# A change to a kernel

A Trainium2 kernel in Tile. Each change is traced through the code before it is run; then its result is given, and at the end why.

## The inputs

From the reference program:

~~~python
D_MODEL = 1024
BATCH = 1
SEQ = 2048
DEPTH = 2
DEC_BATCH = 1
DEC_SEQ = 256
PAST_LEN = 128
N_MIXERS = 2
N_ATTN_LAYERS = (DEPTH + 1) // 2
N_MLSTM_LAYERS = DEPTH // 2
ATTN_HEADS = 16
ATTN_KV_HEADS = 4
ATTN_GROUP = ATTN_HEADS // ATTN_KV_HEADS
ATTN_HEAD_DIM = D_MODEL // ATTN_HEADS
ATTN_WIDTH = ATTN_HEADS * ATTN_HEAD_DIM
ATTN_KV_WIDTH = ATTN_KV_HEADS * ATTN_HEAD_DIM
ATTN_IN = 2 * ATTN_WIDTH + 2 * ATTN_KV_WIDTH
WINDOW = 128
BLOCK = 128
ROPE_THETA = 10000.0
MLSTM_HEADS = 4
MLSTM_V_DIM = D_MODEL // MLSTM_HEADS
MLSTM_QK_DIM = MLSTM_V_DIM // 2
MLSTM_WIDTH = MLSTM_HEADS * MLSTM_V_DIM
MLSTM_QK_WIDTH = MLSTM_HEADS * MLSTM_QK_DIM
MLSTM_N_GATES = 4 * MLSTM_HEADS
MLSTM_IN = 2 * MLSTM_QK_WIDTH + 3 * MLSTM_WIDTH + MLSTM_N_GATES
CHUNK = 64
EPS = 1e-6
NEG_INIT = -1e30
kernel_name = 'hybrid_swa_mlstm_bidir_encoder'
_drawn_inputs = setup_inputs
def setup_inputs(seed: int = 0) -> dict:
    key = jax.random.key(seed)
    ks = jax.random.split(key, 14)
    f32 = jnp.float32
    x_prompt = jax.random.normal(ks[0], (BATCH, SEQ, D_MODEL), f32)
    x_sample = jax.random.normal(ks[1], (DEC_BATCH, DEC_SEQ, D_MODEL), f32)
    norm_g = 1.0 + 0.02 * jax.random.normal(ks[2], (DEPTH, D_MODEL), f32)
    attn_w_in = jax.random.normal(ks[3], (N_ATTN_LAYERS, D_MODEL, ATTN_IN), f32) * D_MODEL ** -0.5
    attn_sink = 0.5 * jax.random.normal(ks[4], (N_ATTN_LAYERS, ATTN_HEADS), f32)
    attn_w_out = jax.random.normal(ks[5], (N_ATTN_LAYERS, ATTN_WIDTH, D_MODEL), f32) * ATTN_WIDTH ** -0.5
    mlstm_w_in = jax.random.normal(ks[6], (N_MLSTM_LAYERS, D_MODEL, MLSTM_IN), f32) * D_MODEL ** -0.5
    ig_bias = 0.1 * jax.random.normal(ks[7], (N_MLSTM_LAYERS, 2, MLSTM_HEADS), f32)
    fg_bias = jnp.linspace(3.0, 6.0, MLSTM_HEADS, dtype=f32)[None, None, :] + 0.1 * jax.random.normal(ks[8], (N_MLSTM_LAYERS, 2, MLSTM_HEADS), f32)
    mlstm_gate_bias = jnp.stack([ig_bias[:, 0], fg_bias[:, 0], ig_bias[:, 1], fg_bias[:, 1]], axis=1).reshape(N_MLSTM_LAYERS, MLSTM_N_GATES)
    mlstm_head_norm = 1.0 + 0.02 * jax.random.normal(ks[9], (N_MLSTM_LAYERS, MLSTM_WIDTH), f32)
    mlstm_w_out = jax.random.normal(ks[10], (N_MLSTM_LAYERS, MLSTM_WIDTH, D_MODEL), f32) * MLSTM_WIDTH ** -0.5
    final_norm_g = 1.0 + 0.02 * jax.random.normal(ks[11], (D_MODEL,), f32)
    return {'x_prompt': x_prompt, 'x_sample': x_sample, 'norm_g': norm_g,
            'attn_w_in': attn_w_in, 'attn_sink': attn_sink, 'attn_w_out': attn_w_out,
            'mlstm_w_in': mlstm_w_in, 'mlstm_gate_bias': mlstm_gate_bias,
            'mlstm_head_norm': mlstm_head_norm, 'mlstm_w_out': mlstm_w_out,
            'final_norm_g': final_norm_g}
def setup_inputs(seed=0):
    import zlib
    import numpy as np
    out = dict(_drawn_inputs(seed))
    spreads = {}
    factors = {'norm_g': 2.82, 'attn_sink': 64.0, 'mlstm_head_norm': 25.545, 'final_norm_g': 7.992}
    for name, (base, spread) in spreads.items():
        noise = np.random.default_rng([zlib.crc32(name.encode()), seed]).standard_normal(out[name].shape)
        drawn = base * np.exp(spread * noise) if base else spread * noise
        out[name] = __import__('jax').numpy.asarray(drawn.astype(out[name].dtype))
    for name, factor in factors.items():
        out[name] = (out[name] * factor).astype(out[name].dtype)
    return out
~~~

## The kernel

This version passes the check below. Parts that the changes do not touch are left out, as marked.

~~~python
# ... lines 1 to 4 stand in the diff
import concourse.bass as bass
import concourse.tile as tile
from concourse import mybir
from concourse.masks import make_identity
F32 = mybir.dt.float32
F32R = mybir.dt.float32r
BF16 = mybir.dt.bfloat16
AF = mybir.ActivationFunctionType
ALU = mybir.AluOpType
AX = mybir.AxisListType
PSUM = bass.MemoryType.PSUM
DRAM = bass.MemoryType.DRAM
D = 1024
KT = D // 128
SEQ, DEC = 2048, 256
NT = (SEQ + DEC) // 128
SEGS = [(0, SEQ // 128), (SEQ // 128, NT)]
HEADS, KVH, HD = 16, 4, 64
GRP = HEADS // KVH
MH, DQK, DV = 4, 128, 256
VW = DV + 2
EPS = 1e-6
NEG = -1e30
MASKED = -1e30
UW = 528
# ... lines 30 to 36 stand in the diff
AORDER = "fffssssfsffffppsvppv"
AORDER1 = "fffssssfsffffppsvppv"
# ... lines 39 to 50 stand in the diff
        if s[0] <= t < s[1]:
            return s
class Trunk:
    def __init__(self, nc, tc, ctx, a):
        self.nc, self.tc, self.ctx, self.a = nc, tc, ctx, a
        cp = self.cp = ctx.enter_context(tc.tile_pool(name="const", bufs=1))
        self.dp = ctx.enter_context(tc.tile_pool(name="dram", bufs=1, space=DRAM))
        self.ident = cp.tile([128, 128], F32, tag="ident", name="ident")
# ... lines 59 to 64 left out
        self.scr = cp.tile([128, 1024], F32, tag="scr", name="scr")
        cut = lambda c, n: self.scr[:, c:c + n]
        self.gates = cut(0, NT * 16).rearrange("p (t n) -> p t n", t=NT)
        self.gbias = cut(NT * 16, 16)
# ... lines 69 to 75 stand in the diff
        self.xring, self.nx = self.slots(self.xp, NXA), 0
# ... lines 77 to 83 stand in the diff
        self.Cb = dt("Cb", [128, MH, VW])
        self.rows = self.dp.tile([2, 2, NT * MH, 128], F32, tag="rows", name="rows")
    def stage(self, src, tag="rawx", bufs=None, pool=None):
        n = src.shape[-1]
        raw = (pool or self.sp).tile([128, UW], F32, tag=tag, name=tag, bufs=bufs or NRX)
        self.nc.sync.dma_start(raw[:, :n], src)
        return raw[:, :n]
    def split(self, src, eng=None):
        nc = self.nc
        pool, *kw = self.xring[self.nx % len(self.xring)]
        self.nx += 1
        hi, lo = (pool.tile([128, 512], F32R, name=n, **k) for n, k in zip(("xhi", "xlo"), kw))
        nc.scalar.copy(hi[:], src)
        (eng or nc.vector).tensor_sub(lo[:], src, hi[:].bitcast(F32))
# ... lines 98 to 143 stand in the diff
            xh, xl = xs[kt]
            wh, wl, n = wb[kt]
            nc.tensor.matmul(o[:, :n], xh, wh, start=kt == 0, stop=False)
            nc.tensor.matmul(o[:, :n], xh, wl, start=False, stop=False)
            nc.tensor.matmul(o[:, :n], xl, wh, start=False, stop=kt == KT - 1)
    def rms(self, pool, src, out, n=D):
        nc = self.nc
        junk = pool.tile([128, 512], BF16, tag="junk", name="junk", bufs=1)
        ss = pool.tile([128, n // 512], F32, tag="ss", name="ss", bufs=2)
        for i in range(n // 512):
            nc.scalar.activation(junk[:], src[i], AF.Square, accum_out=ss[:, i:i + 1])
        for i in range(1, n // 512):
            nc.vector.tensor_add(ss[:, 0:1], ss[:, 0:1], ss[:, i:i + 1])
        nc.vector.tensor_scalar(ss[:, 0:1], ss[:, 0:1], 1.0 / n, EPS, ALU.mult, ALU.add)
        nc.gpsimd.tensor_tensor(out, ss[:, 0:1], self.epst[:, 0:1], ALU.pow)
    def attn_core(self):
        nc, tc, a = self.nc, self.tc, self.a
        with ExitStack() as st:
            pe = st.enter_context(tc.tile_pool(name="a1e", bufs=2, reuse_waits="tile"))
            p = st.enter_context(tc.tile_pool(name="a1", bufs=2, reuse_waits="tile"))
            pq = st.enter_context(tc.tile_pool(name="a1tq", bufs=1, space=PSUM, reuse_waits="tile"))
            ps = st.enter_context(tc.tile_pool(name="a1ps", bufs=1, space=PSUM, reuse_waits="tile"))
            one = st.enter_context(tc.tile_pool(name="a1c", bufs=1, reuse_waits="tile"))
# ... lines 167 to 188 left out
                t12 = pe.tile([128, 2, 4, HD], F32, tag="t2", name="kt", bufs=1)
                t1, t2 = t12[:, 0], t12[:, 1]
                kd = pe.tile([128, 4, 2, HD], F32, tag="t1", name="kd", bufs=2)
# ... lines 192 to 201 left out
            def q(t, hf, xs, cs):
                pj = self.pj()
# ... lines 204 to 206 left out
                t1 = pe.tile([128, 8, HD], F32, tag="t1", name="t1", bufs=2)
                t2 = pe.tile([128, 8, HD], F32, tag="t2", name="t2", bufs=1)
                self.rot(pj[:].rearrange("p (h d) -> p h d", d=HD), t1[:], t2[:], cs, 8)
                nc.gpsimd.tensor_add(t1[:], t1[:], t2[:])
                pt = pq.tile([128, 4, 128], F32, tag="tq", name="pqt")
# ... lines 212 to 214 left out
                nc.scalar.copy(Q[0:64, 0], pt[0:64])
                nc.scalar.copy(Q[64:128, 1], pt[64:128])
                nc.vector.tensor_sub(Q[64:128, 0], pt[0:64], Q[0:64, 0].bitcast(F32))
                nc.vector.tensor_sub(Q[0:64, 1], pt[64:128], Q[64:128, 1].bitcast(F32))
                QS[t, hf] = Q
                yield
            X, CS = {}, {}
# ... lines 222 to 227 stand in the diff
            nc.sync.dma_start(mask[:], a["mask"])
# ... lines 229 to 235 stand in the diff
                sl = sorted(b % 3 for b in kbs)
                vof = {b % 3: Vr[b] for b in kbs}
                nk = len(sl)
                step = sl[1] - sl[0]
                win = slice(sl[0], sl[-1] + 1, step)
                Ss, PTs = {}, {}
                def scores():
                    for g in range(KVH):
# ... lines 244 to 259 left out
                        nm = p.tile([128, 4], F32, tag="nm", name="nm", bufs=3)
# ... lines 261 to 264 left out
                        rs = p.tile([128, 4], F32, tag="rs", name="rs", bufs=3)
# ... lines 266 to 276 left out
                            tp = ps.tile([128, 4, 128], F32, tag="tr", name="ptp", bufs=2)
# ... lines 278 to 284 left out
                def values():
                    for P in range(2):
                        o = ps.tile([128, 512], F32, tag="o", name="o", bufs=1)
                        for j in range(nk):
                            for gg in range(2):
                                g = 2 * P + gg
                                nc.tensor.matmul(o[gg * 64:(gg + 1) * 64, :], vof[sl[j]][:, g * HD:(g + 1) * HD],
                                                 PTs[g][j][:], start=j == 0, stop=j == nk - 1)
                        ob = self.scr[:, P * 512:(P + 1) * 512]
                        nc.scalar.copy(ob, o[:])
                        nc.sync.dma_start(self.oT[t][:, P * 512:(P + 1) * 512], ob)
                        yield
# ... lines 297 to 305 left out
            for g in zip(front(0), front(1)):
                pass
            for t in range(NT):
                gens = dict(zip("spv", core(t)))
                gens["f"] = front(t + 2) if t + 2 < NT else iter(())
                for k in AORDER1 if t == NT - 3 else AORDER2 if t > NT - 3 else AORDER:
                    next(gens[k], None)
# ... lines 313 to 438 stand in the diff
        with ExitStack() as st:
            p = st.enter_context(tc.tile_pool(name="gt", bufs=1, side="right", reuse_waits="tile"))
            ps = self.gps
            tri = p.tile([128, 2, 128], F32, tag="tri", name="tri")
# ... lines 443 to 480 left out
            nxt = p.tile([1, 2, NT, MH], F32, tag="nxt", name="nxt")
# ... lines 482 to 521 left out
    def parts(self, p, src, nm, bufs=1, raw=()):
        nc = self.nc
        lo = p.tile([128, MH, VW], F32R, tag=nm, name=nm, bufs=bufs)
        hi = p.tile([128, MH, VW], F32R, tag=nm + "h", name=nm + "h", bufs=bufs)
# ... lines 526 to 531 left out
    def weighted_k(self, p, t, d, raw=()):
        nc = self.nc
        k = self.stage(self.k[t][:].rearrange("p h d -> p (h d)"), *raw).rearrange("p (h d) -> p h d", h=MH)
        lo = p.tile([128, MH, DQK], F32R, tag="kl", name="kl", bufs=1)
        hi = p.tile([128, MH, DQK], F32R, tag="kh", name="kh", bufs=1)
        nc.gpsimd.tensor_mul(k, k, self.w[:, d, t, :].unsqueeze(2).to_broadcast([128, MH, DQK]))
        nc.scalar.copy(hi[:], k)
        nc.vector.tensor_sub(lo[:], k, hi[:].bitcast(F32))
        return hi, lo
    def state_update(self, ps, d, t, kw, v, C, Cout, first, heads=range(MH), bufs=2):
        nc = self.nc
        for h in heads:
            cu = ps.tile([128, VW], F32, tag="cu", name="cu", bufs=bufs)
            for i, (ik, iv) in enumerate(((0, 0), (0, 1), (1, 0))):
                nc.tensor.matmul(cu[:], kw[ik][:, h, :], v[iv][:, h, :], start=i == 0, stop=i == 2)
            if first:
                nc.scalar.copy(Cout[:, h, :], cu[:])
            else:
                nc.vector.scalar_tensor_tensor(Cout[:, h, :], C[:, h, :], self.spm[:, d, t, h:h + 1], cu[:], ALU.mult, ALU.add)
    def mlstm_gates_states(self):
# ... lines 552 to 561 stand in the diff
                s0, s1 = seg_of(t)
                if t < s1 - 1:
                    nc.sync.dma_start(self.Cb[t][:], prev[:])
# ... lines 565 to 608 stand in the diff
            pool = lambda n, **k: st.enter_context(tc.tile_pool(name=n, bufs=2, reuse_waits="tile", **k))
            TRP, TRT = self.sps, "s"
            py, pm, pv, p, pe = pool("b3y", side="right"), pool("b3m"), pool("b3v"), pool("b3"), self.early
            ps = pool("b3ps", space=PSUM)
            cm = py.tile([128, 2, 128], F32, tag="cm", name="cm", bufs=1)
# ... lines 614 to 618 left out
            W, H, R = {}, {}, {}
            def weights(t):
                s0, s1 = seg_of(t)
                qT = (p if t % 2 else pe).tile([128, MH, 128], F32, tag="qT", name="qT", bufs=1)
                nc.sync.dma_start(qT[:], self.qT[t][:])
                kT = (p if t % 2 else pe).tile([128, MH, 128], F32, tag="kT", name="kT", bufs=1)
# ... lines 625 to 652 left out
            def core(t):
                s0, s1 = seg_of(t)
# ... lines 655 to 659 left out
                for h in range(MH):
# ... lines 661 to 668 left out
                    den = num[:, :, DV]
                    nc.vector.scalar_tensor_tensor(r[:], den, -1.0, self.em[:, :, t, h], ALU.mult, ALU.max)
                    nc.vector.tensor_tensor(r[:], r[:], den, ALU.max)
                    nc.vector.reciprocal(r[:], r[:])
                    nc.scalar.mul(hh[:, h], num[:, 0, :DV], r[:, 0:1])
                    nc.vector.scalar_tensor_tensor(hh[:, h], num[:, 1, :DV], r[:, 1:2], hh[:, h], ALU.mult, ALU.add)
                    nc.scalar.activation(junk[:], hh[:, h], AF.Square, accum_out=ss[:, h:h + 1])
# ... lines 676 to 686 stand in the diff
                yield
            def update(t):
                s0, s1 = seg_of(t)
                if t == s1 - 1:
                    state[t + 1] = None
                    return
                kw = self.weighted_k(py, t, 0, () if t < KX else ("raww", NRW))
                yield
                C = p.tile([128, MH, VW], F32, tag="C", name="C", bufs=2)
                state[t + 1] = C
                for h in range(MH):
                    self.state_update(ps, 0, t, kw, W[t][3], state[t], C, t == s0, [h], 1)
                    yield
            def back(t):
                hh = H[t][:].rearrange("p h d -> p (h d)")
                xs = []
                for b in range(2):
                    tp = TRP.tile([128, 4, 128], F32, tag=TRT, name="tr", bufs=1)
# ... lines 705 to 711 left out
                for b in range(2):
                    po = self.pj()
                    for qt in range(4):
                        self.project(po, xs, w[b], range(qt * 2, qt * 2 + 2))
                        if qt == 3:
                            nc.vector.tensor_add(x[b], x[b], po[:])
                        yield
                rs = p.tile([128, 1], F32, tag="rs", name="rs", bufs=2)
                self.rms(p, x, rs[:])
                for b in range(2):
                    cols = slice(b * 512, (b + 1) * 512)
# ... lines 723 to 738 stand in the diff
                        pass
    def run(self, y):
# ... lines 741 to 761 stand in the diff
        nc.vector.tensor_mul(t1, src, cs[:, 0:1, :].to_broadcast([128, nh, HD]))
        hh = HD // 2
        nc.vector.tensor_mul(t2.rearrange("p h (a d) -> p h a d", a=2),
                             src.rearrange("p h (a d) -> p h a d", a=2)[:, :, ::-1, :],
                             cs[:, 1:2, :].rearrange("p o (a d) -> p o a d", a=2).to_broadcast([128, nh, 2, hh]))
# ... lines 767 to 775 left out
def host_inputs(inp):
    f = np.float32
    x = np.concatenate([np.asarray(inp["x_prompt"])[0], np.asarray(inp["x_sample"])[0]], 0)
    xT = np.ascontiguousarray(x.reshape(NT, 128, KT, 128).transpose(0, 3, 2, 1)).reshape(NT, 128, D)
# ... lines 780 to 809 left out
    d["final_g"] = np.ascontiguousarray(np.asarray(inp["final_norm_g"])).reshape(1, D)
    d["tri"] = np.ascontiguousarray(np.stack([a_ <= c_, a_ >= c_], 1).astype(f))
    d["causal"] = np.ascontiguousarray(np.where(np.stack([a_ <= c_, a_ >= c_], 1), 0.0, MASKED).astype(f))
    import ml_dtypes
    d["mask"] = m.astype(ml_dtypes.bfloat16)
    return d
# ... lines 816 to 822 stand in the diff
    with tile.TileContext(nc, schedule_with_timeline_sim=True) as tc:
        with ExitStack() as ctx:
            Trunk(nc, tc, ctx, a).run(y)
    r = run_bass_kernel_spmd(nc, [arrays], core_ids=[0]).results[0]["y"]
    return r[None, :SEQ], r[None, SEQ:]
~~~

## The check

Each version is built for the chip and then run in the instruction-level simulator with its race detector on. The run must end, and the outputs must be finite and agree with the reference within bounds. A version can fail by a data race, a semaphore race, a deadlock, NaN or inf, wrong values, a read of memory that it has not written, or a refusal by the build. The simulator fills memory that was never written with NaN and refuses most reads of bytes that still belong to an earlier tile. Tile gives a tile its slot at its first write; tiles of one tag take their slots in the order in which the code first writes them, while other ready work may be reordered; a deadlock over slots is found when the kernel is built.

## Change 1, to the kernel above

~~~diff
--- before.py
+++ after.py
@@ -1,4 +1,5 @@
 import math
+from collections import deque
 from contextlib import ExitStack
 from itertools import product
 import numpy as np
@@ -30,7 +31,13 @@
 NRW = 4
 NRX = 3
 NXA = 4
-NXB = 0
+NXM = 4
+NRM = 3
+NRV = 3
+NWX = 8
+XOPS = ("a11", "s2", "a12", "s3", "s1", "a22", "s4")
+WOPS = ("b11", "t2", "b21", "t3", "t1", "t4", "b22")
+PAIRS = [(t, t + 1) for t in range(0, NT, 2)]
 NSM = 11
 NPT = 3
 SPT = 18
@@ -39,12 +46,8 @@
 AORDER2 = "ssppsspvpv"
 KX, WL = 0, 0
 PH3, PL3 = (), ()
-PH1, PL1 = (1, 5), (4,)
-LASTB = (0, 1, 2, 3)
 EA, ES, EQ = 2, 18, 0
 ORDER = "cubwbubccucbcbuwubbbbbbw"
-PHI = (1, 3, 5, 7)
-PLO = (2, 6)
 STARTS = ((0, 0, 0), (2, 1, 0), (3, 0, 1), (5, 1, 1))
 def seg_of(t):
     for s in SEGS:
@@ -69,7 +72,8 @@
         for i, n in enumerate(("b", "u", "w", "spm", "em")):
             setattr(self, n, cut(NT * 16 + 16 + i * 2 * NT * MH, 2 * NT * MH).rearrange("p (d t h) -> p d t h", d=2, t=NT))
         self.den = cp.tile([128, NT, 2, 4, 2], F32, tag="den", name="den")
-        self.wp = ctx.enter_context(tc.tile_pool(name="w", bufs=16))
+        self.wp = ctx.enter_context(tc.tile_pool(name="w", bufs=1))
+        self.free = deque((self.wp, f"w{i}") for i in range(16))
         self.sp = ctx.enter_context(tc.tile_pool(name="stage", bufs=1))
         self.xp = ctx.enter_context(tc.tile_pool(name="xparts", bufs=NXA))
         self.slots = lambda pool, n: [(pool, {"tag": "xhi"}, {"tag": "xlo"})] * n
@@ -77,7 +81,7 @@
         self.oT = [self.dp.tile([128, D], F32, tag=f"oT{t}", name=f"oT{t}") for t in range(NT)]
         self.x2 = [self.dp.tile([128, D], F32, tag=f"x2_{t}", name=f"x2_{t}") for t in range(NT)]
         dt = lambda n, sh: [self.dp.tile(sh, F32, tag=f"{n}{t}", name=f"{n}{t}") for t in range(NT)]
-        self.xn2T = dt("xn2T", [128, D])
+        self.xn2T, self.hgT = dt("xn2T", [128, D]), dt("hgT", [128, D])
         self.qT, self.kT = dt("qT", [128, MH, 128]), dt("kT", [128, MH, 128])
         self.k, self.v = dt("k", [128, MH, DQK]), dt("v", [128, MH, VW])
         self.go = dt("go", [128, D])
@@ -98,46 +102,173 @@
         return [(hi[:, j * 128:(j + 1) * 128], lo[:, j * 128:(j + 1) * 128]) for j in range(4)]
     def load_x(self, src, eng=None):
         return sum((self.split(self.stage(src[:, h * 512:(h + 1) * 512]), eng) for h in range(2)), [])
-    def load_w(self, src, units, g=None, first=0, pool_hi=(), pool_lo=(), before={}):
+    def slot(self):
+        pool, tag = self.free.popleft()
+        lo = pool.tile([128, 512], F32R, tag=tag + "l", name="wlo", bufs=1)
+        hi = pool.tile([128, 512], F32R, tag=tag + "h", name="whi", bufs=1)
+        self.taken.append((pool, tag))
+        return hi, lo
+    def load_w(self, src, units, g=None, pool_hi=(), pool_lo=(), before={}):
         nc = self.nc
         w = []
         c0 = 0
-        for i, widths in enumerate(units, first):
+        for widths in units:
             n = sum(widths)
-            pool = self.wp if i < 2 else (self.wy if i == 2 else self.wx)
             blocks = [[] for _ in widths]
             for kt in range(KT):
                 if kt in before:
                     fn, *args = before[kt]
                     fn(*args)
-                uw = UW if i == 3 else 512
-                lo = pool.tile([128, uw], F32R, tag="wl", name="wlo")
-                hi = pool.tile([128, uw], F32R, tag="wh", name="whi")
                 raw = self.stage(src[kt * 128:(kt + 1) * 128, c0:c0 + n], "raww", NRW)
                 gk = None if g is None else g[:, kt:kt + 1]
-                if kt in pool_lo:
-                    if g is not None:
-                        nc.gpsimd.tensor_scalar(raw, raw, gk, 1.0, ALU.mult, ALU.mult)
-                    nc.scalar.copy(hi[:, :n], raw)
-                    nc.gpsimd.tensor_sub(lo[:, :n], raw, hi[:, :n].bitcast(F32))
-                else:
-                    if kt in pool_hi:
-                        nc.gpsimd.tensor_scalar(hi[:, :n], raw, 1.0 if g is None else gk, 1.0, ALU.mult, ALU.mult)
-                    elif g is None:
-                        nc.scalar.copy(hi[:, :n], raw)
-                    else:
-                        nc.scalar.activation(hi[:, :n], raw, AF.Copy, scale=gk)
-                    if g is None:
-                        nc.vector.tensor_sub(lo[:, :n], raw, hi[:, :n].bitcast(F32))
-                    else:
-                        nc.vector.scalar_tensor_tensor(lo[:, :n], raw, gk, hi[:, :n].bitcast(F32), ALU.mult, ALU.subtract)
                 c = 0
                 for j, wd in enumerate(widths):
-                    blocks[j].append((hi[:, c:c + wd], lo[:, c:c + wd], wd))
+                    hi, lo = (x[:, :wd] for x in self.slot())
+                    r = raw[:, c:c + wd]
+                    if kt in pool_lo:
+                        if g is not None:
+                            nc.gpsimd.tensor_scalar(r, r, gk, 1.0, ALU.mult, ALU.mult)
+                        nc.scalar.copy(hi, r)
+                        nc.gpsimd.tensor_sub(lo, r, hi.bitcast(F32))
+                    else:
+                        if kt in pool_hi:
+                            nc.gpsimd.tensor_scalar(hi, r, 1.0 if g is None else gk, 1.0, ALU.mult, ALU.mult)
+                        elif g is None:
+                            nc.scalar.copy(hi, r)
+                        else:
+                            nc.scalar.activation(hi, r, AF.Copy, scale=gk)
+                        if g is None:
+                            nc.vector.tensor_sub(lo, r, hi.bitcast(F32))
+                        else:
+                            nc.vector.scalar_tensor_tensor(lo, r, gk, hi.bitcast(F32), ALU.mult, ALU.subtract)
+                    blocks[j].append((hi, lo, wd))
                     c += wd
             w += blocks
             c0 += n
         return w
+    def release(self):
+        self.free.extend(self.taken)
+        self.taken = []
+    def winograd_w(self, src, c0, g=None):
+        nc = self.nc
+        W = {k: [None] * 4 for k in WOPS}
+        at = {}
+        def load(i, row, col):
+            kt = row * 4 + i
+            raw = self.raw(self.wraws)
+            nc.sync.dma_start(raw, src[kt * 128:(kt + 1) * 128, c0 + col * 512:c0 + (col + 1) * 512])
+            if g is not None:
+                nc.scalar.mul(raw, raw, g[:, kt:kt + 1])
+            return raw
+        def part(op, i, raw):
+            hi, lo = self.slot()
+            at[op, i] = self.taken[-1]
+            nc.scalar.copy(hi[:], raw)
+            nc.vector.tensor_sub(lo[:], raw, hi[:].bitcast(F32))
+            W[op][i] = hi[:], lo[:], 512
+        for i in range(4):
+            part("b11", i, load(i, 0, 0))
+        for i in range(4):
+            t1, b12, b22, b21 = load(i, 0, 0), load(i, 0, 1), load(i, 1, 1), load(i, 1, 0)
+            t2 = self.raw(self.wraws)
+            nc.gpsimd.tensor_sub(t1, b12, t1)
+            nc.gpsimd.tensor_sub(t2, b22, t1)
+            part("t2", i, t2)
+            part("b21", i, b21)
+            nc.gpsimd.tensor_sub(b12, b22, b12)
+            part("t3", i, b12)
+            part("t1", i, t1)
+            nc.gpsimd.tensor_sub(b21, b21, t2)
+            part("t4", i, b21)
+            part("b22", i, b22)
+        self.taken = [at[op, i] for op in WOPS for i in range(4)]
+        return W
+    def raw(self, ring=None):
+        ring = ring or self.raws
+        pool, tag, bufs = ring[0]
+        ring.rotate(-1)
+        return pool.tile([128, UW], F32, tag=tag, name=tag, bufs=bufs)[:, :512]
+    def winograd_x(self, s0, s1, X):
+        nc = self.nc
+        def load(s, h):
+            r = self.raw()
+            nc.sync.dma_start(r, s[:, h * 512:(h + 1) * 512])
+            return r
+        a11 = load(s0, 0)
+        X["a11"] = self.split(a11)
+        yield
+        a21, a22 = load(s1, 0), load(s1, 1)
+        x1, x2 = self.raw(), self.raw()
+        nc.gpsimd.tensor_add(x1, a21, a22)
+        nc.gpsimd.tensor_sub(x2, x1, a11)
+        X["s2"] = self.split(x2)
+        yield
+        a12 = load(s0, 1)
+        X["a12"] = self.split(a12)
+        yield
+        nc.gpsimd.tensor_sub(a21, a11, a21)
+        X["s3"] = self.split(a21)
+        yield
+        X["s1"] = self.split(x1)
+        yield
+        nc.gpsimd.tensor_sub(a12, a12, x2)
+        X["a22"] = self.split(a22)
+        yield
+        X["s4"] = self.split(a12)
+        yield
+    def half_product(self, o, xs, ws, more=False):
+        nc = self.nc
+        for i, ((xh, xl), (wh, wl, _)) in enumerate(zip(xs, ws)):
+            nc.tensor.matmul(o, xh, wh, start=i == 0 and not more, stop=False, skip_group_check=more)
+            nc.tensor.matmul(o, xh, wl, start=False, stop=False, skip_group_check=more)
+            nc.tensor.matmul(o, xl, wh, start=False, stop=i == 3, skip_group_check=more)
+    def winograd(self, pair, X, W, use, side):
+        nc = self.nc
+        t0, t1 = pair
+        u = lambda: self.mid.tile([128, 512], F32, tag="u", name="u", bufs=3)[:]
+        a, b = self.pj(), self.pj()
+        self.half_product(a[:], X["a11"], W["b11"])
+        u1, u2, u3 = u(), u(), u()
+        nc.scalar.copy(u1, a[:])
+        side()
+        self.half_product(b[:], X["s2"], W["t2"])
+        nc.vector.tensor_add(u2, u1, b[:])
+        side()
+        self.half_product(a[:], X["a12"], W["b21"], True)
+        use(t0, 0, a[:], None)
+        side()
+        c = self.cdp.tile([128, 512], F32, tag="cd", name="c", bufs=2)
+        self.half_product(c[:], X["s3"], W["t3"])
+        nc.vector.tensor_add(u3, u2, c[:])
+        side()
+        d = self.cdp.tile([128, 512], F32, tag="cd", name="d", bufs=2)
+        self.half_product(d[:], X["s1"], W["t1"])
+        use(t1, 1, d[:], u3)
+        side()
+        self.half_product(c[:], X["a22"], W["t4"], True)
+        use(t1, 0, c[:], u2)
+        side()
+        self.half_product(d[:], X["s4"], W["b22"], True)
+        use(t0, 1, d[:], u2)
+        side()
+    def winograd_pass(self, xT, W, use, done=None, following=None, first=None):
+        X = first
+        if X is None:
+            X = {}
+            for _ in self.winograd_x(xT[0], xT[1], X):
+                pass
+        for n, pair in enumerate(PAIRS):
+            nxt = {}
+            after = (xT[pair[0] + 2], xT[pair[1] + 2]) if n + 1 < len(PAIRS) else following
+            gen = self.winograd_x(*after, nxt) if after else iter(())
+            self.winograd(pair, X, W, use, lambda: next(gen, None))
+            for _ in gen:
+                pass
+            if done:
+                done(n, pair)
+            X = nxt
+        self.release()
+        return X
     def project(self, o, xs, wb, kts=range(KT)):
         nc = self.nc
         for kt in kts:
@@ -222,6 +353,7 @@
             X[0], X[1] = [], []
             def half(t, h):
                 X[t] += self.split(self.stage(a["xT"][t][:, h * 512:(h + 1) * 512]), nc.gpsimd if h else nc.vector)
+            self.taken = []
             w = self.load_w(a["w_qkv"], [[512]], self.g[:, 0], before={k: (half, t, h) for k, t, h in STARTS})
             CS[0] = scales(0)
             CS[1] = scales(1)
@@ -229,7 +361,8 @@
             nc.sync.dma_start(nsink[:], a["sink"].to_broadcast([128, HEADS]))
             nc.vector.tensor_copy(sink[:], nsink[:])
             nc.vector.tensor_scalar_mul(nsink[:], nsink[:], -1.0)
-            w += self.load_w(a["w_qkv"][:, 512:], [[512]] * 2, self.g[:, 0], first=1)
+            w += self.load_w(a["w_qkv"][:, 512:], [[512]] * 2, self.g[:, 0])
+            self.release()
             def core(t):
                 s0, s1 = seg_of(t)
                 kbs = [b for b in (t - 1, t, t + 1) if s0 <= b < s1]
@@ -313,126 +446,105 @@
                 for g in gens.values():
                     for _ in g:
                         pass
-    def attn_out(self):
+    def attn_gate(self):
         nc, tc, a = self.nc, self.tc, self.a
         with ExitStack() as st:
-            pg = st.enter_context(tc.tile_pool(name="a2g", bufs=4, reuse_waits="tile"))
             p = st.enter_context(tc.tile_pool(name="a2", bufs=2, reuse_waits="tile"))
-            pt = st.enter_context(tc.tile_pool(name="a2tr", bufs=1, space=PSUM, reuse_waits="tile"))
-            ps = st.enter_context(tc.tile_pool(name="a2ps", bufs=1, space=PSUM, reuse_waits="tile"))
-            G = {}
-            X, HG = {}, {}
-            def load(t):
-                X[t] = self.load_x(a["xT"][t])
-            def zgate(t, b):
-                pz = self.pj()
-                self.project(pz, X[t], wz[b])
+            pt = st.enter_context(tc.tile_pool(name="a2tr", bufs=2, space=PSUM, reuse_waits="tile"))
+            xT = [a["xT"][t] for t in range(NT)]
+            def use(t, b, o, u):
                 rs = self.rstd[:, t:t + 1]
-                gt = pg.tile([128, 512], F32, tag="G", name="G")
-                nc.scalar.activation(gt[:], pz[:], AF.Sigmoid, scale=rs)
-                nc.vector.scalar_tensor_tensor(gt[:], pz[:], rs, gt[:], ALU.mult, ALU.mult)
+                if u is not None:
+                    s = p.tile([128, 512], F32, tag="s", name="s", bufs=2)[:]
+                    nc.vector.tensor_add(s, o, u)
+                    o = s
+                gt = p.tile([128, 512], F32, tag="G", name="G", bufs=3)
+                nc.scalar.activation(gt[:], o, AF.Sigmoid, scale=rs)
+                nc.vector.scalar_tensor_tensor(gt[:], o, rs, gt[:], ALU.mult, ALU.mult)
                 gh = gt[:].rearrange("p (h d) -> p h d", d=HD)
                 nc.gpsimd.tensor_mul(gh, gh, self.den[:, t, b].rearrange("p c g -> p (c g)").unsqueeze(2).to_broadcast([128, 8, HD]))
-                G[t, b] = gt
-            def gated(t):
-                HG[t] = []
+                oT = p.tile([128, 512], F32, tag="oT", name="oT", bufs=4)
+                nc.sync.dma_start(oT[:], self.oT[t][:, b * 512:(b + 1) * 512])
+                tp = pt.tile([128, 4, 128], F32, tag="tr", name="tr")
+                for j in range(4):
+                    nc.tensor.transpose(tp[:, j, :], gt[:, j * 128:(j + 1) * 128], self.ident[:])
+                nc.vector.tensor_mul(oT[:], oT[:], tp[:].rearrange("p c q -> p (c q)"))
+                nc.sync.dma_start(self.hgT[t][:, b * 512:(b + 1) * 512], oT[:])
+            W = self.winograd_w(a["w_z"], 0, self.g[:, 0])
+            return self.winograd_pass(xT, W, use, following=self.hgT[:2])
+    def attn_out(self, first):
+        nc, tc, a = self.nc, self.tc, self.a
+        with ExitStack() as st:
+            p = st.enter_context(tc.tile_pool(name="a3", bufs=2, reuse_waits="tile"))
+            ps = st.enter_context(tc.tile_pool(name="a3ps", bufs=2, space=PSUM, reuse_waits="tile"))
+            xs = {}
+            def use(t, b, o, u):
+                x = p.tile([128, 512], F32, tag="x", name="x", bufs=6)[:]
+                cols = slice(b * 512, (b + 1) * 512)
+                nc.sync.dma_start(x, a["x"][t * 128:(t + 1) * 128, cols])
+                if u is None:
+                    nc.vector.tensor_add(x, x, o)
+                else:
+                    nc.gpsimd.tensor_add(x, x, u)
+                    nc.vector.tensor_add(x, x, o)
+                nc.sync.dma_start(self.x2[t][:, cols], x)
+                xs[t, b] = x
+                if (t, 1 - b) in xs:
+                    norm(t, [xs[t, 0], xs[t, 1]])
+            def norm(t, x):
+                rs = p.tile([128, 1], F32, tag="rs", name="rs", bufs=2)
+                self.rms(p, x, rs[:])
                 for b in range(2):
-                    oT = self.wg.tile([128, 512], F32, tag="oT", name="oT")
-                    nc.sync.dma_start(oT[:], self.oT[t][:, b * 512:(b + 1) * 512])
-                    tp = pt.tile([128, 4, 128], F32, tag="tr", name="tr")
+                    nc.gpsimd.tensor_scalar(x[b], x[b], rs[:], 1.0, ALU.mult, ALU.mult)
+                    tp = ps.tile([128, 4, 128], F32, tag="tr2", name="tr2")
                     for j in range(4):
-                        nc.tensor.transpose(tp[:, j, :], G[t, b][:, j * 128:(j + 1) * 128], self.ident[:])
-                    nc.vector.tensor_mul(oT[:], oT[:], tp[:].rearrange("p c q -> p (c q)"))
-                    HG[t] += self.split(oT[:])
-            def residual(t):
-                x = p.tile([128, D], F32, tag="x", name="x", bufs=2)
-                nc.sync.dma_start(x[:], a["x"][t * 128:(t + 1) * 128, :])
-                return x
-            def out(t, b, x):
-                po = (ps.tile([128, 512], F32, tag="po", name="po", bufs=2) if t else self.pj())
-                self.project(po, HG[t], wo[b])
-                nc.vector.tensor_add(x[:, b * 512:(b + 1) * 512], x[:, b * 512:(b + 1) * 512], po[:])
-            def norm(t, x):
-                nc.sync.dma_start(self.x2[t][:], x[:])
-                rs = p.tile([128, 1], F32, tag="rs", name="rs", bufs=2)
-                self.rms(p, [x[:, :512], x[:, 512:]], rs[:])
-                nc.gpsimd.tensor_scalar(x[:], x[:], rs[:], 1.0, ALU.mult, ALU.mult)
-                for b in range(2):
-                    tp = ps.tile([128, 4, 128], F32, tag="tr2", name="tr2", bufs=1)
-                    for j in range(4):
-                        nc.tensor.transpose(tp[:, j, :], x[:, (b * 4 + j) * 128:(b * 4 + j + 1) * 128], self.ident[:])
+                        nc.tensor.transpose(tp[:, j, :], x[b][:, j * 128:(j + 1) * 128], self.ident[:])
                     xo = p.tile([128, 4, 128], F32, tag="xo", name="xo", bufs=2)
-                    nc.scalar.copy(xo[:], tp[:])
+                    nc.vector.tensor_mul(xo[:], tp[:], self.g[:, 1, b * 4:(b + 1) * 4].unsqueeze(2).to_broadcast([128, 4, 128]))
                     nc.sync.dma_start(self.xn2T[t][:, b * 512:(b + 1) * 512], xo[:].rearrange("p c q -> p (c q)"))
-            load(0)
-            load(1)
-            wz = self.load_w(a["w_z"], [[512]] * 2, self.g[:, 0], 0, PHI, PLO)
-            wo = self.load_w(a["w_ao"], [[512]], None, 2, PHI, PLO)
-            for b in range(2):
-                for t in range(2):
-                    zgate(t, b)
-            for t in range(NT):
-                if t > 1 and t + 1 < NT:
-                    load(t + 1)
-                    zgate(t + 1, 0)
-                gated(t)
-                if t == 0:
-                    load(2)
-                    zgate(2, 0)
-                    wo += self.load_w(a["w_ao"][:, 512:], [[512]], first=3)
-                if t > 1 and t + 1 < NT:
-                    zgate(t + 1, 1)
-                x = residual(t)
-                out(t, 0, x)
-                if t == 0:
-                    zgate(2, 1)
-                out(t, 1, x)
-                norm(t, x)
-    def mlstm_qkv(self):
+            W = self.winograd_w(a["w_ao"], 0)
+            return self.winograd_pass(self.hgT, W, use, following=self.xn2T[:2], first=first)
+    def mlstm_qkv(self, first):
         nc, tc, a = self.nc, self.tc, self.a
         with ExitStack() as st:
             p = st.enter_context(tc.tile_pool(name="b1", bufs=2, reuse_waits="tile"))
             ps = st.enter_context(tc.tile_pool(name="b1ps", bufs=1, space=PSUM, reuse_waits="tile"))
-            units = [[512], [512], [512], [272, 256]]
             nc.sync.dma_start(self.gbias, a["gbias"].to_broadcast([128, 16]))
-            xs = {t: self.load_x(self.xn2T[t]) for t in (0, 1)}
-            w = self.load_w(a["w_qkvg"], units, self.g[:, 1], 0, PH1, PL1)
-            def transposed(src, dst, nm):
-                tp = ps.tile([128, MH, 128], F32, tag="tr", name="tr", bufs=2)
+            def use(t, b, o, u):
+                y = p.tile([128, MH, DQK], F32, tag="qk"[b], name="qk"[b], bufs=2)
+                yf = y[:].rearrange("p h d -> p (h d)")
+                if u is None:
+                    nc.scalar.copy(yf, o)
+                else:
+                    nc.vector.tensor_add(yf, o, u)
+                if b:
+                    nc.scalar.mul(yf, yf, DQK ** -0.5)
+                    nc.sync.dma_start(self.k[t][:], y[:])
+                tp = ps.tile([128, MH, 128], F32, tag="tr", name="tr", bufs=1)
                 for h in range(MH):
-                    nc.tensor.transpose(tp[:, h, :], src[:, h, :], self.ident[:])
-                o = p.tile([128, MH, 128], F32, tag=nm, name=nm, bufs=2)
-                (nc.scalar.copy if nm == "qT" else nc.vector.tensor_copy)(o[:], tp[:])
-                nc.sync.dma_start(dst[:], o[:])
-            for ts in [[0, 1]] + [[t] for t in range(2, NT - 2)] + [[NT - 2, NT - 1]]:
-                vs = {}
-                for t in ts:
-                    if t not in xs:
-                        xs[t] = self.load_x(self.xn2T[t])
-                    vs[t] = p.tile([128, MH, VW], F32, tag="v", name="v", bufs=3)
-                    nc.gpsimd.memset(vs[t][:, :, DV:], 1.0)
-                for b in range(5):
-                    for t in ts:
-                        pj = self.pj()
-                        self.project(pj, xs[t], w[b])
-                        v = vs[t]
-                        if b == 0:
-                            q = p.tile([128, MH, DQK], F32, tag="q", name="q", bufs=2)
-                            nc.scalar.copy(q[:].rearrange("p h d -> p (h d)"), pj[:])
-                            transposed(q, self.qT[t], "qT")
-                        elif b == 1:
-                            k = p.tile([128, MH, DQK], F32, tag="k", name="k", bufs=2)
-                            nc.vector.tensor_scalar_mul(k[:].rearrange("p h d -> p (h d)"), pj[:], DQK ** -0.5)
-                            nc.sync.dma_start(self.k[t][:], k[:])
-                            transposed(k, self.kT[t], "kT")
-                        elif b == 2:
-                            nc.scalar.copy(v[:, 1:3, :DV], pj[:].rearrange("p (h d) -> p h d", h=2))
-                        elif b == 3:
-                            nc.vector.tensor_copy(v[:, 0, :DV], pj[:, :DV])
-                            nc.vector.tensor_add(self.gates[:, t, :], pj[:, DV:DV + 16], self.gbias)
-                        else:
-                            nc.vector.tensor_copy(v[:, 3, :DV], pj[:, :DV])
-                            nc.sync.dma_start(self.v[t][:], v[:])
+                    nc.tensor.transpose(tp[:, h, :], y[:, h, :], self.ident[:])
+                yT = p.tile([128, MH, 128], F32, tag="yT", name="yT", bufs=2)
+                (nc.vector.tensor_copy if b else nc.scalar.copy)(yT[:], tp[:])
+                nc.sync.dma_start((self.kT if b else self.qT)[t][:], yT[:])
+            W = self.winograd_w(a["w_qkvg"], 0)
+            self.winograd_pass(self.xn2T, W, use, first=first)
+            w = self.load_w(a["w_qkvg"][:, 1024:], [[512], [272, 256]])
+            self.release()
+            for t in range(NT):
+                xs = self.load_x(self.xn2T[t])
+                v = p.tile([128, MH, VW], F32, tag="v", name="v", bufs=2)
+                nc.gpsimd.memset(v[:, :, DV:], 1.0)
+                for b in range(3):
+                    pj = self.pj()
+                    self.project(pj, xs, w[b])
+                    if b == 0:
+                        nc.scalar.copy(v[:, 1:3, :DV], pj[:].rearrange("p (h d) -> p h d", h=2))
+                    elif b == 1:
+                        nc.vector.tensor_copy(v[:, 0, :DV], pj[:, :DV])
+                        nc.vector.tensor_add(self.gates[:, t, :], pj[:, DV:DV + 16], self.gbias)
+                    else:
+                        nc.vector.tensor_copy(v[:, 3, :DV], pj[:, :DV])
+                nc.sync.dma_start(self.v[t][:], v[:])
     def gate_sums(self):
         nc, tc, a = self.nc, self.tc, self.a
         n1 = NT * MH
@@ -552,10 +664,8 @@
         nc, tc, a = self.nc, self.tc, self.a
         with ExitStack() as st:
             pe = st.enter_context(tc.tile_pool(name="b2", bufs=2, reuse_waits="tile"))
-            p = st.enter_context(tc.tile_pool(name="b2s", bufs=2, reuse_waits="tile"))
+            p = st.enter_context(tc.tile_pool(name="b2s", bufs=1, reuse_waits="tile"))
             ps = st.enter_context(tc.tile_pool(name="b2ps", bufs=1, space=PSUM, reuse_waits="tile"))
-            xs = {t: self.load_x(self.xn2T[t]) for t in (NT - 1, NT - 2)}
-            w = self.load_w(a["w_oz"], [[512]] * 4, self.g[:, 1])
             prev = None
             def back_state(t):
                 nonlocal prev
@@ -565,44 +675,30 @@
                 if t > s0:
                     kw = self.weighted_k(p, t, 1)
                     v = self.parts(p, self.v[t], "v")
-                    C = p.tile([128, MH, VW], F32, tag="C", name="C", bufs=2)
-                    self.state_update(ps, 1, t, kw, v, prev, C, t == s1 - 1)
-                    prev = C
-            for ts in [[NT - 1, NT - 2]] + [[t] for t in range(NT - 3, 1, -1)] + [[0, 1]]:
-                go = {}
-                late = NT - 1 in ts
-                if not late:
-                    for t in ts[::-1]:
-                        back_state(t)
-                for t in ts:
-                    if t not in xs:
-                        xs[t] = self.load_x(self.xn2T[t])
-                    go[t] = self.early.tile([128, D], F32, tag="go", name="go", bufs=2)
-                done = set()
-                for b in (LASTB if 0 in ts else range(4)):
-                    for t in ts:
-                        pj = self.pj()
-                        self.project(pj, xs[t], w[b])
-                        gb = go[t][:, b // 2 * 512:b // 2 * 512 + 512]
-                        if (t, b // 2) not in done:
-                            done.add((t, b // 2))
-                            e = gb
-                            nc.scalar.activation(gb, pj[:], AF.Sigmoid)
-                        else:
-                            e = pe.tile([128, 512], F32, tag="e", name="e", bufs=2)[:]
-                            nc.scalar.activation(e, pj[:], AF.Sigmoid)
-                        if b % 2 == 0:
-                            nc.vector.tensor_mul(e, e, pj[:])
-                        if e is not gb:
-                            nc.vector.tensor_mul(gb, gb, e)
-                for t in ts:
-                    if t > 1:
-                        nc.sync.dma_start(self.go[t][:], go[t][:])
-                if late:
-                    xs[NT - 3] = self.load_x(self.xn2T[NT - 3])
-                    for t in ts:
-                        back_state(t)
-            self.kept = go
+                    if t == s1 - 1:
+                        prev = p.tile([128, MH, VW], F32, tag="C", name="C", bufs=1)
+                    self.state_update(ps, 1, t, kw, v, prev, prev, t == s1 - 1)
+            X = None
+            for b in range(2):
+                part = {}
+                def use(t, h, o, u, b=b):
+                    if u is not None:
+                        s = pe.tile([128, 512], F32, tag="s", name="s", bufs=2)[:]
+                        nc.vector.tensor_add(s, o, u)
+                        o = s
+                    e = pe.tile([128, 512], F32, tag="e", name="e", bufs=3)[:]
+                    nc.scalar.activation(e, o, AF.Sigmoid)
+                    if h == 0:
+                        (nc.vector if u is None else nc.gpsimd).tensor_mul(e, e, o)
+                    if t not in part:
+                        part[t] = e
+                        return
+                    o = part.pop(t)
+                    nc.gpsimd.tensor_mul(e, e, o)
+                    nc.sync.dma_start(self.go[t][:, b * 512:(b + 1) * 512], e)
+                W = self.winograd_w(a["w_oz"], b * 1024)
+                X = self.winograd_pass(self.xn2T, W, use, lambda n, pair: back_state(NT - 1 - b * len(PAIRS) - n),
+                                       self.xn2T[:2] if b == 0 else None, X)
     def mlstm_core(self, y):
         nc, tc, a = self.nc, self.tc, self.a
         with ExitStack() as st:
@@ -676,11 +772,8 @@
                     yield
                 nc.vector.tensor_scalar(ss[:], ss[:], 1.0 / DV, EPS, ALU.mult, ALU.add)
                 nc.gpsimd.tensor_tensor(ss[:], ss[:], self.epst[:].to_broadcast([128, MH]), ALU.pow)
-                if t in self.kept:
-                    go = self.kept[t]
-                else:
-                    go = pe.tile([128, D], F32, tag="go", name="go", bufs=2)
-                    nc.sync.dma_start(go[:], self.go[t][:])
+                go = p.tile([128, D], F32, tag="go", name="go", bufs=2)
+                nc.sync.dma_start(go[:], self.go[t][:])
                 for h in range(MH):
                     nc.vector.scalar_tensor_tensor(hh[:, h], hh[:, h], ss[:, h:h + 1], go[:, h * DV:(h + 1) * DV], ALU.mult, ALU.mult)
                 H[t] = hh
@@ -723,16 +816,17 @@
                     nc.vector.scalar_tensor_tensor(x[b], x[b], rs[:], fg[:, cols], ALU.mult, ALU.mult)
                     nc.sync.dma_start(y[t * 128:(t + 1) * 128, cols], x[b])
                 yield
+            self.free = deque(x for x in self.free if x[0] is self.wp)
             for _ in weights(0):
                 pass
             if not WL:
-                w += self.load_w(a["w_mo"], [[512]] * 2, self.g[:, 2], 0, PH3, PL3)
+                w += self.load_w(a["w_mo"], [[512]] * 2, self.g[:, 2], PH3, PL3)
             for t in range(NT + 1):
                 gens = {"c": core(t) if t < NT else iter(()), "u": update(t) if t < NT else iter(()),
                         "b": back(t - 1) if t > 0 else iter(()), "w": weights(t + 1) if t + 1 < NT else iter(())}
                 for i, k in enumerate(ORDER):
                     if t == 0 and i == WL and WL:
-                        w += self.load_w(a["w_mo"], [[512]] * 2, self.g[:, 2], 0, PH3, PL3)
+                        w += self.load_w(a["w_mo"], [[512]] * 2, self.g[:, 2], PH3, PL3)
                     next(gens[k], None)
                 for g in gens.values():
                     for _ in g:
@@ -741,21 +835,25 @@
         nc, tc, a, ctx = self.nc, self.tc, self.a, self.ctx
         pjp = ctx.enter_context(tc.tile_pool(name="pjp", bufs=2, space=PSUM))
         self.pj = lambda: pjp.tile([128, 512], F32, tag="pj", name="pj")
-        with tc.tile_pool(name="wy", bufs=8, side="right") as self.wy:
-            with tc.tile_pool(name="gx", bufs=4, reuse_waits="tile") as self.wg:
-                self.attn_core()
-                wx = tc.tile_pool(name="wx", bufs=8, side="right", reuse_waits="tile")
-                self.wx = wx.__enter__()
-                self.attn_out()
-            self.xring, self.nx = self.slots(self.xp, NXA), 0
+        with tc.tile_pool(name="wy", bufs=1, side="right") as wy:
+            self.free.extend((wy, f"y{i}") for i in range(8))
+            self.attn_core()
+            self.sps = ctx.enter_context(tc.tile_pool(name="sps", bufs=1, space=PSUM, reuse_waits="tile"))
             with ExitStack() as st:
-                st.push(wx)
-                self.sps = ctx.enter_context(tc.tile_pool(name="sps", bufs=1, space=PSUM, reuse_waits="tile"))
+                right = lambda n, **k: st.enter_context(tc.tile_pool(name=n, bufs=1, side="right", reuse_waits="tile", **k))
+                wx, self.mid = right("wx"), right("mid")
+                self.cdp = st.enter_context(tc.tile_pool(name="cdp", bufs=2, space=PSUM, side="right", reuse_waits="tile"))
+                self.free.extend((wx, f"x{i}") for i in range(NWX))
+                self.xring, self.nx = self.slots(self.xp, NXA) + self.slots(self.mid, NXM), 0
+                self.raws = deque([(self.sp, "rawx", NRX)] * NRX + [(self.mid, "rawm", NRM)] * NRM)
+                self.wraws = deque([(self.sp, "raww", NRW)] * NRW + [(self.mid, "rawv", NRV)] * NRV)
+                first = self.attn_out(self.attn_gate())
                 with tc.tile_pool(name="gps", bufs=1, space=PSUM, reuse_waits="tile") as self.gps:
-                    self.mlstm_qkv()
+                    self.mlstm_qkv(first)
                     self.gate_sums()
                 self.early = ctx.enter_context(tc.tile_pool(name="b3e", bufs=2, reuse_waits="tile"))
                 self.mlstm_gates_states()
+            self.xring, self.nx = self.slots(self.xp, NXA), 0
         self.mlstm_core(y)
     def rot(self, src, t1, t2, cs, nh):
         nc = self.nc
@@ -816,7 +914,7 @@
 def kernel(**inputs):
     import concourse.bacc as bacc
     from concourse.bass_utils import run_bass_kernel_spmd
-    nc = bacc.Bacc("TRN2", target_bir_lowering=False, num_devices=1)
+    nc = bacc.Bacc("TRN2", target_bir_lowering=False, num_devices=1, dynamic_dma_scratch_size=1024)
     arrays = host_inputs(inputs)
     a = {n: nc.dram_tensor(n, v.shape, mybir.dt.from_np(v.dtype), kind="ExternalInput").ap() for n, v in arrays.items()}
     y = nc.dram_tensor("y", (SEQ + DEC, D), F32, kind="ExternalOutput").ap()
~~~

### Trace

1. Hunks in order.
 - Header: constants `NXM=4`, `NRM=3`, `NRV=3`, `NWX=8`, `WOPS`, `PAIRS` (9 pairs, as NT is 18).
 - `__init__`: pool `w` gets bufs=1 and a deque `free` of 16 tags; `hgT` is added in DRAM.
 - `slot`, `load_w`, `release`: one weight block per tag, hi and lo.
 - `winograd_w`, `raw`, `winograd_x`, `half_product`, `winograd`, `winograd_pass`: seven half products per pair of token tiles, PSUM tags `pj` and `cd`, SBUF tags `u`, `rawx/rawm`, `raww/rawv`.
 - `attn_core`: sets `taken`, releases after the loads.
 - `attn_gate`, `attn_out`, `mlstm_qkv`, `mlstm_gates_states`: rewritten on these passes.
 - `mlstm_core`: `go` is always loaded, `free` is filtered to `wp`.
 - `run`: pools `wy`, `wx`, `mid`, `cdp`, all rings; `nx` reset.
 - Builder: `dynamic_dma_scratch_size=1024`.

2. Is the algebra right? T1=b12-b11, T2=b22-T1, T3=b22-b12, and `tensor_sub(b21, b21, t2)` gives -T4. S1=a21+a22, S2=S1-a11, S3=a11-a21, S4=a12-S2. Outputs:
 - (t0,0): a11·b11+a12·b21.
 - (t1,1): u3+S1·T1, with u3 = P1+S2T2+S3T3.
 - (t1,0): u2+S3T3+a22·(-T4).
 - (t0,1): u2+S1T1+S4·b22.
 These are the four Winograd outputs.

3. Does reopening a PSUM group keep its sum? `half_product(a[:], X["a12"], W["b21"], True)` uses start=False on the bank that the first group wrote. The Trainium skill's PSUM page says that a matmul without `first_mm` adds where the bit is set and that reads by ScalarE or VectorE do not change the bits. Each tile `a`, `c`, `d` is [128, 512] fp32, 2048 bytes, one whole bank, so no other group clears it. The read `nc.scalar.copy(u1, a[:])` stands before the second group in the same tile, and Tile orders that pair.

4. Are new operands legal? In `mlstm_gates_states`, `(nc.vector if u is None else nc.gpsimd).tensor_mul(e, e, o)` has PSUM `o` only with VectorE; otherwise `o = s` is SBUF. In `attn_out` GpSimd adds `u`, which is SBUF. `tensor_mul(oT[:], oT[:], tp...)` takes one PSUM input. All are legal.

5. Where did `g[:, 1]` go? It left the `w_qkvg` and `w_oz` loads and entered `tensor_mul(xo[:], tp[:], self.g[:, 1, b * 4:(b + 1) * 4]...)`, feature on the partition, block index b*4+j. It is applied once.

6. Weight slots. `attn_core` takes 24 of 16+8 and returns them; `x0..x7` make 32. A pass takes 28. The next pass first takes the 4 left over, then tags in order of last use; its writes wait for matmuls of the previous pass, which need nothing from it. `mlstm_qkv` then takes 8+16=24. No shortage.

7. Small tags. `u`: three per pair, bufs=3. In `attn_out` four `x` tiles live per pair, bufs=6. `e`: (t0,0) and (t1,1) wait in `part`, (t1,0) is third and frees (t1,1) and itself, so the fourth fits in bufs=3. `raws`: six calls per pair on a ring of 3+3, each with explicit `bufs`. PSUM in `attn_gate`: pj 2, cd 2, tr 2, plus `sps`, at most 8 if `sps` holds one or two; that closes.

8. The x ring. `self.xring = self.slots(self.xp, NXA) + self.slots(self.mid, NXM)` has eight entries, four meant for `mid`. `slots` gives `{"tag": "xhi"}, {"tag": "xlo"}` without bufs, so `split` calls `pool.tile(..., tag="xhi")` with the pool's own count. `xp` has bufs=NXA=4. But `mid` is made by `right`, with `bufs=1`. So ring entries 4 to 7 all name one physical hi slot and one lo slot. `mid` therefore holds one split, not four.

9. Does that block the Winograd passes? Pair 0 takes indices 0..6: a11, s2, a12, s3 in `xp`; s1, a22, s4 in `mid`. a22's write waits for s1's half product. Each half product reads a single split, and products come in the same order as splits, so s1 finishes without a22, then a22, then s4. Pair 1 starts at index 7: a11 waits for s4 of pair 0. The last trips behave alike. These passes are serialised but advance.

10. Does it block `load_x`? After `qkv`'s pass comes `xs = self.load_x(self.xn2T[t])`, two splits both kept for three projections. The index must be counted. `nx` is 0 before `attn_gate`.
 - Gate: 7 initially, 8×7 in the loop, 7 for `following`: 70.
 - `attn_out`: `first` given, 8×7+7=63, sum 133.
 - q/k pass: `first` given, no `following`, 8×7=56, sum 189.
 189 mod 8 = 5. For t=0 the halves take indices 5 and 6, both in `mid`.

11. Trace of t=0. Half 0 takes the sole `mid` xhi/xlo slots once s4 or its predecessor is done. Half 1's first write `nc.scalar.copy(hi[:], src)` needs the same xhi slot, so it waits for the last reader of half 0, which is `project(pj, xs, w[b])` at b=2, kt=3. `project` at b=0 runs kt 0..3 on half 0, then kt 4..7 on half 1, which is unwritten. Could the scheduler run all half-0 matmuls first, for b=0, 1 and 2? `pj` has bufs=2: b=0 and b=1 hold both banks with unfinished groups, and neither can be read out and released before half 1 arrives. b=2's tile gets no bank. So half 1 waits for b=2, b=2 waits for a `pj` bank, and the bank waits for half 1. The cycle holds in every order of ready work.

12. Could something else free the slot? `release()` only returns weight tags; the ring is reset to `xp` alone only after `mlstm_gates_states`. Nothing breaks the cycle.

13. SBUF space, as an earlier refusal: w 64 KiB, wy 32, wx 32, xp 16, stage about 14.4, mid about 22.4, before constants and phase pools. Several pools are left out, so the total cannot be formed; the scratch cut from 16 KiB to 1 KiB gives room.

14. Weighing: algebra, PSUM accumulation, operands and weight slots close. The certain fault is the single-slot `mid` split ring, hit by the first tile of the v/gate loop in `mlstm_qkv`. It needs no unlucky schedule and should appear when the kernel is built, as a deadlock over slots. A space refusal is the only competitor that would be met earlier.

Verdict before the run: it deadlocks (chance of passing: 5 in 100).

### Result

The version deadlocked.

~~~text
DeadlockException: Deadlock detected!
Tile v_13266 (needed by I-13267, InstMemset from kernel.py::536) is waiting for a slot of tag 'v' (without tag= or offset=, a tile's tag is its name) of pool 'b1' (bufs=2); all of that tag's slots are held by v_13078, v_13172.
Tile whi_14980 (needed by I-14981, InstTensorCopy from kernel.py::166) is waiting for a slot of tag 'y7h' of pool 'wy' (bufs=1); all of that tag's slots are held by whi_12947.
Tile xhi_13074 (needed by I-13076, InstTensorCopy from kernel.py::100) is waiting for a slot of tag 'xhi' (without tag= or offset=, a tile's tag is its name) of pool 'mid' (bufs=1); all of that tag's slots are held by xhi_13068.
Tile whi_14976 (needed by I-14977, InstTensorCopy from kernel.py::166) is waiting for a slot of tag 'w10h' of pool 'w' (bufs=1); all of that tag's slots are held by whi_12941.
Tile whi_15008 (needed by I-15009, InstTensorCopy from kernel.py::166) is waiting for a slot of tag 'w15h' of pool 'w' (bufs=1); all of that tag's slots are held by whi_12971.
Tile rawv_15024 (needed by I-15025, InstDMACopy from kernel.py::159) is waiting for a slot of tag 'rawv' (without tag= or offset=, a tile's tag is its name) of pool 'mid' (bufs=3); all of that tag's slots are held by rawv_14983, rawv_14985, rawv_14987.
Tile pj_13133 (needed by I-13134, InstMatmult from kernel.py::277) is waiting for a slot of tag 'pj' (without tag= or offset=, a tile's tag is its name) of pool 'pjp' (bufs=2); all of that tag's slots are held by pj_13080, pj_13106.
Tile whi_14999 (needed by I-15000, InstTensorCopy from kernel.py::166) is waiting for a slot of tag 'x2h' of pool 'wx' (bufs=1); all of that tag's slots are held by whi_12959.
Tile whi_15017 (needed by I-15018, InstTensorCopy from kernel.py::166) is waiting for a slot of tag 'x3h' of pool 'wx' (bufs=1); all of that tag's slots are held by whi_12983.
[cut]
~~~

## Trying a fix

Steps 8 to 11 found this fault: `xhi_13074` waits on `xhi` of `mid` (bufs=1), held by `xhi_13068`, while `pj_13133` waits on both `pj` banks. The ring must name only slots that exist; `NXM = 1` does so without the 12 KiB that four real ones add.

~~~diff
--- before.py
+++ after.py
@@ -32,5 +32,5 @@
 NRX = 3
 NXA = 4
-NXM = 4
+NXM = 1
 NRM = 3
 NRV = 3
~~~

The ring becomes four `xp` entries and one `mid` entry, five distinct slots, so two consecutive splits of `load_x` never share one. The Winograd passes read their splits in the order of writing and still advance. No SBUF is added. The risk is a second fault in parts that the deadlock hid, such as a wait between `back_state` and the raw ring. Passing is somewhat more likely than not. Chance of passing: 66 in 100.

The patched version passed the check.

The run confirms that five ring entries on five slots pass the build and the simulator; the patched version was not run on a chip. The patch cures the fault and adds no explicit ordering edge. An `xp` slot now comes round again after five splits instead of eight, so a split there waits for the readers of a more recent one. It gives up the four `mid` splits that `NXM = 4` asked for, though one was real. Another place to mend is `slots`, which drops its `n` as a count of buffers; four real splits, and whether their 12 KiB fit, were not tested.

## Why change 1 failed

The deciding rule, from the code and the message: a tag has only its pool's `bufs` slots unless the call says otherwise, and a slot returns after its last reader. A ring entry that repeats a tag adds no slot, so a consumer that keeps two splits alive needs two slots behind its entries, whether of one tag with enough `bufs` or of two tags. Before the change the ring held only `xp` entries, and `bufs=NXA` covered all four.

On a chip. The build stops while the instructions are being ordered, so no program exists and nothing reaches a chip.

The trace in hindsight. The forecast of a deadlock was right. Steps 8, 10 and 11 decided it and hold. The counts 70, 133 and 189 and the 28 and 24 weight blocks hold on recount. Step 7 rested partly on left-out uses of `sps`, and step 13 left the space total open. The failing run could not test the algebra and accumulation of steps 2 and 3; the patched version ran both, and its outputs agreed with the reference within bounds. No second fault showed.

To carry over. When a hand-made ring of buffers is extended with entries from another pool, compare the number of entries with the `bufs` that each tag really gets there, and find any consumer that keeps more splits alive at once than there are slots behind the entries it is given.
